# A change to a kernel

A Trainium2 kernel in Tile. Each change is traced through the code before it is run; then its result is given, and at the end why.

## The inputs

From the reference program:

~~~python
D_MODEL = 1024
BATCH = 1
SEQ = 256
DEPTH = 2
N_MIXERS = 2
N_RG_LAYERS = (DEPTH + 1) // 2
N_NSA_LAYERS = DEPTH // 2
RMS_EPS = 1e-6
D_FF = 4 * D_MODEL
D_RNN = D_MODEL
RG_BLOCKS = 4
RG_BLOCK_W = D_RNN // RG_BLOCKS
CONV_W = 4
RG_C = 8.0
N_HEADS = 16
HEAD_DIM = D_MODEL // N_HEADS
N_KV_GROUPS = 4
HEADS_PER_GROUP = N_HEADS // N_KV_GROUPS
CMP_LEN = 32
CMP_STRIDE = 16
CMP_RATIO = CMP_LEN // CMP_STRIDE
SLC_LEN = 64
N_SELECT = 16
WINDOW = 512
Q_BLOCK = 128
Q_COLS = N_HEADS * HEAD_DIM
KV_COLS = N_KV_GROUPS * HEAD_DIM
GATE_COLS = 3 * N_HEADS
NSA_IN_COLS = Q_COLS + 6 * KV_COLS + GATE_COLS
ALIBI_MAX = 8.0
NEG_INF = -1e30
FORCE_BONUS = 1e4
CHUNK = 64
N_A = DEPTH // 2
N_B = DEPTH - N_A
ALPHA = (2.0 * DEPTH) ** 0.25
BETA = (8.0 * DEPTH) ** -0.25
A_HEAD_DIM = 64
A_HEADS = D_MODEL // A_HEAD_DIM
LORA_W = 64
LORA_A = 64
LORA_G = 128
GN_EPS = 64e-5
B_HEAD_DIM = 64
B_HEADS = D_MODEL // (2 * B_HEAD_DIM)
SUBLN_EPS = 1e-5
REL_BUCKETS = 32
REL_MAX_DIST = 128
def setup_inputs(seed=0):
    out = dict(first_inputs(seed))
    for name, value in second_inputs(seed + 1).items():
        if name != "x":
            out[name + "_2"] = value
    return out
def setup_inputs(seed=0):
    import zlib
    import numpy as np
    out = dict(_drawn_inputs(seed))
    spreads = {}
    factors = {'norm_mix': 4.052,
     'norm_final': 2.861,
     'rg_b_a': 8.0,
     'rg_b_x': 8.0,
     'nsa_b_gate': 51.377,
     'nsa_pe_k': 60.474,
     'nsa_pe_v': 39.862,
     'a_w1_2': 5.345,
     'a_w2_2': 5.247,
     'a_a0_2': 6.697,
     'a_lnx_g_2': 16.612,
     'a_lnx_b_2': 44.118,
     'b_lam_2': 3.976,
     'b_subln_g_2': 5.523,
     'norm_ffn': 3.864}
    for name, (base, spread) in spreads.items():
        noise = np.random.default_rng([zlib.crc32(name.encode()), seed]).standard_normal(out[name].shape)
        drawn = base * np.exp(spread * noise) if base else spread * noise
        out[name] = __import__('jax').numpy.asarray(drawn.astype(out[name].dtype))
    for name, factor in factors.items():
        out[name] = (out[name] * factor).astype(out[name].dtype)
    return out
~~~

## The kernel

This version passes the check below. Parts that the changes do not touch are left out, as marked.

~~~python
import math
from contextlib import ExitStack
import concourse.bass as bass
import concourse.tile as tile
from concourse import mybir
from concourse.masks import make_identity
from concourse._compat import with_exitstack
F32 = mybir.dt.float32
F32R = mybir.dt.float32r
AF = mybir.ActivationFunctionType
ALU = mybir.AluOpType
AX = mybir.AxisListType
PSUM = bass.MemoryType.PSUM
P = 128
D = 1024
NT = D // P
# ... lines 17 to 19 left out
_VECS = [
    ("norm_mix0", 8), ("norm_ffn0", 8), ("norm_mix1", 8), ("norm_ffn1", 8), ("norm_final", 8),
    ("conv_w", 32), ("conv_b", 8), ("b_a", 8), ("b_x", 8), ("lam", 8),
    ("b_gate", 1), ("mu", 48), ("w0", 8), ("a0", 8), ("k_k", 8), ("k_a", 8), ("r_k", 8),
# ... lines 24 to 33 left out
NA, SC = 8, range(8)
# ... lines 35 to 40 left out
LAMBDA_INIT = 0.8 - 0.6 * math.exp(-0.3)
DECAY = math.exp(-0.5)
# ... lines 43 to 52 left out
class Net:
    def __init__(self, ctx, tc, T):
        self.ctx, self.tc, self.nc, self.T = ctx, tc, tc.nc, T
# ... lines 56 to 81 left out
    def v(self, name, j):
        o, w = _VOFF[name]
        return self.vec[:, o + j : o + j + 1]
# ... lines 85 to 97 left out
        return self.ps.tile([P, 512], F32, tag="bank", name="bank")
    def chain(self, *ops):
        last = {}
        for op in ops:
            e = op.ins.engine
            if e in last:
                self.tc.add_manual_dep(op.ins, last[e].name,
                                       mybir.DependencyInfo(mybir.DependencyClass.NoSync, mybir.DependencyReason.DATA),
                                       reason="issue order")
# ... lines 107 to 109 left out
        bank = self.bank()
# ... lines 111 to 134 left out
    def mm3(self, out, w, cols, xh, xl, start, stop):
        mm = self.nc.tensor.matmul
        wh, wl = w[0][:, cols], w[1][:, cols]
        mm(out, lhsT=wh, rhs=xh, start=start, stop=False, skip_group_check=True)
        mm(out, lhsT=wh, rhs=xl, start=False, stop=False, skip_group_check=True)
        mm(out, lhsT=wl, rhs=xh, start=False, stop=stop, skip_group_check=True)
    def pair(self, src, xh, xl, w=None, late=False, between=None):
        bank = self.bank()
# ... lines 143 to 150 left out
    def add_pair(self, bank, w, xh, xl, ks, late=False):
        xh, xl = self.ktiles(xh), self.ktiles(xl)
        wh, wl = w
        terms = [(0, wh, xh), (1, wh, xl), (2, wl, xh)]
        order = [(k, m, t) for k in ks for m in range(2) for t in terms]
        if late:
            order.sort(key=lambda o: o[2][0] == 1)
        left = [len(order) // 2] * 2
        for i, (k, m, (_, a, x)) in enumerate(order):
# ... lines 160 to 164 left out
    def stream(self, srcs, w=None, urgent=(), shared={}, after={}):
        srcs = list(enumerate(srcs))
        w = w or self.weights(srcs.pop(0)[1])
        while w:
            nxt = None
            if srcs:
                n, src = srcs.pop(0)
                with self.tc.high_priority() if n in urgent else ExitStack():
                    nxt = self.weights(src, shared.get(n), after=after.get(n, ()),
                                       copy=self.nc.vector if n in urgent else None)
            yield w
            w = nxt
    def split(self, src, hi, lo, eng=None):
        return (self.nc.scalar.activation(hi, src, AF.Copy),
                (eng or self.nc.vector).tensor_sub(lo, src, hi.bitcast(F32)))
    def split_all(self, X):
        hi, lo = self.B(F32R), self.B(F32R)
        for b in range(4):
            s = slice(2 * b, 2 * b + 2)
            self.split(X[:, s], hi[:, s], lo[:, s])
        return hi, lo
    def gain_split(self, X, j, g, hi, lo):
        nc = self.nc
        return [nc.scalar.activation(hi[:, j], X[:, j], AF.Copy, scale=self.v(g, j)),
                nc.vector.scalar_tensor_tensor(lo[:, j], X[:, j], self.v(g, j), hi[:, j].bitcast(F32),
                                               op0=ALU.mult, op1=ALU.subtract)]
# ... lines 191 to 198 left out
        bank = self.bank()
# ... lines 200 to 202 left out
    def inverse_rms(self, bank, eps=None):
# ... lines 204 to 206 left out
        self.fence2 = (nc.scalar.activation(sd, bank[:, :S], AF.Sqrt, bias=eps if eps is not None else self.eps_rms),
                       nc.vector.reciprocal(rb[:, 0], sd))
        return rb.to_broadcast([P, 2, S]), rb
    def load(self, g=None, src=None):
# ... lines 211 to 213 left out
        if src is not None:
            w = self.raw.tile([P, 2048], F32, tag="raw", name="raw")
            wh = self.hi.tile([P, 2048], F32R, tag="hi", name="whi")
            wl = self.lo.tile([P, 2048], F32R, tag="lo", name="wlo")
# ... lines 218 to 227 left out
        for b in range(4):
# ... lines 229 to 231 left out
            self.split(w[:, c], wh[:, c], wl[:, c], nc.vector if b == 3 else nc.gpsimd)
        for b in range(4):
            self.square_acc(X, b, acc)
        return X, (hi, lo, acc), (wh, wl)
# ... lines 236 to 274 left out
    def warm(self, f, after):
        t = self.mid.tile([1, 1], F32, tag="warm", name="warm", bufs=1)
        return self.nc.scalar.activation(t, after, f, scale=0.0)
    def layer_norm(self, X, l, n, srcs=None):
        split = srcs is not None
# ... lines 280 to 298 left out
        def add(n, src, first=False, last=False):
            return mm(sums[n], lhsT=self.ones, rhs=src, start=first, stop=last, skip_group_check=True)
        def take(i, bank):
# ... lines 302 to 304 left out
            if i == 0:
                Y, spare = self.B(), self.B()
                ad, aq = spare[:, 0:2], spare[:, 2:4]
                if split:
                    w0 = self.weights(srcs[0])
                nc.vector.scalar_tensor_tensor(Y[:, s], X[:, s], ALPHA, bank, op0=ALU.mult, op1=ALU.add)
                if split:
# ... lines 312 to 318 left out
                self.chain(nc.scalar.activation(pivot, sums[0], AF.Copy, scale=4.0),
                           nc.scalar.activation(Y[:, 6:8], X[:, 6:8], AF.Copy, scale=ALPHA))
                for t in pairs[1:3]:
                    nc.vector.scalar_tensor_tensor(Y[:, t], X[:, t], ALPHA, wide(pivot), op0=ALU.mult, op1=ALU.subtract)
# ... lines 323 to 325 left out
            elif i < 3:
# ... lines 327 to 331 left out
                if i == 2:
                    nc.vector.tensor_add(ad[:, 0], ad[:, 0], ad[:, 1])
                    on_pool.append(nc.gpsimd.tensor_add(aq[:, 0], aq[:, 0], aq[:, 1]))
                    if split:
# ... lines 336 to 344 left out
            if split:
# ... lines 346 to 350 left out
        def end():
            if split:
# ... lines 353 to 355 left out
            add(0, ad[:, 0], first=True)
            for j in range(2):
                add(0, Y[:, 6 + j], last=j == 1)
            add(1, aq[:, 0], first=True)
            for j in range(2):
                add(1, sq[:, j], last=j == 1)
            if split:
# ... lines 363 to 376 left out
            if split:
# ... lines 378 to 380 left out
            do(nc.scalar.activation(sd, sd, AF.Sqrt, bias=self.eps_ln))
# ... lines 382 to 384 left out
            if split:
                on_pool.extend(self.cut_lo(w, h, nc.gpsimd) for w, h in ((w1, 1), (w2, 0), (w2, 1)))
            rb = self.mid.tile([P, S], F32, tag="rb", name="rb", bufs=2)
            if split:
                lo = self.B(F32R)
                cs = [spare[:, (4 + j) % 7] for j in range(NT)]
                def shift(j):
                    do(nc.scalar.activation(cs[j], sd, AF.Copy, scale=self.v(b, j)))
                shift(0)
                do(nc.vector.reciprocal(rb, sd))
                fix = self.M(tag="sq", bufs=2)[0:64]
                do(nc.scalar.activation(fix[0:32, 1], copy[0:32], AF.Copy, scale=-1.0))
# ... lines 397 to 399 left out
                for j in range(NT):
                    do(nc.vector.scalar_tensor_tensor(Y[:, j], Y[:, j], self.v(g, j), cs[j], op0=ALU.mult, op1=ALU.add))
# ... lines 402 to 421 left out
            do(nc.vector.reciprocal(rb, sd))
            for s in pairs:
                do(nc.vector.tensor_mul(Y[:, s], Y[:, s], wide(rb)))
                j = s.start
                nc.scalar.activation(Y[:, j], Y[:, j], AF.Identity, scale=self.v(g, j), bias=self.v(b, j))
                j += 1
                do(nc.vector.tensor_scalar(Y[:, j], Y[:, j], self.v(g, j), self.v(b, j), op0=ALU.mult, op1=ALU.add))
# ... lines 429 to 431 left out
    def mlp_core(self, xh, xl, up, down, acc=None, rb=None, first=None, take=None, more=False):
# ... lines 433 to 436 left out
        def part(c, w, uh, ul, b, by_tile=False):
            order = [(kt, 2 * b + i) for kt in range(2) for i in range(2)]
            if by_tile:
                order.sort(key=lambda t: t[1])
            for kt, m in order:
# ... lines 442 to 444 left out
        def hidden(bank, after=()):
            u = self.M(tag="t")
            uh, ul = self.M(F32R, tag="uh", bufs=2), self.M(F32R, tag="ul", bufs=2)
            ops = (nc.vector.scalar_tensor_tensor(u, bank, 0.0, rb, op0=ALU.max, op1=ALU.mult),
                   nc.scalar.activation(u, u, AF.Square), *self.split(u, uh, ul))
# ... lines 450 to 479 left out
    def lru_const(self):
# ... lines 481 to 486 left out
        nc.scalar.activation(y, y, AF.Exp, scale=-1.0)
        nc.vector.tensor_scalar_add(z, y, 2.0)
        nc.vector.reciprocal(z, z)
        nc.vector.tensor_mul(z, z, y)
        nc.vector.tensor_mul(z2, z, z)
        nc.vector.tensor_scalar(acc, z2, 1.0 / 19, 1.0 / 17, op0=ALU.mult, op1=ALU.add)
# ... lines 493 to 496 left out
        nc.vector.tensor_scalar(z, lam, -1.0, 0.0, op0=ALU.mult, op1=ALU.max)
        nc.vector.scalar_tensor_tensor(acc, acc, 2.0, z, op0=ALU.mult, op1=ALU.add)
        nc.vector.tensor_scalar_mul(cv, acc, -8.0)
        self.lru_c = cv
    def rglru(self, hi, lo, acc, w0):
        nc, T = self.nc, self.T
        sm = self.sm
# ... lines 504 to 508 left out
        def conv(q):
# ... lines 510 to 516 left out
            for j in (2 * q, 2 * q + 1):
                nc.scalar.activation(xb[:, j], cpad[:, j, 3:], AF.Identity, scale=tap(3, j), bias=self.v("conv_b", j))
            for j in (2 * q, 2 * q + 1):
                for n in range(3):
                    did.append(nc.vector.scalar_tensor_tensor(xb[:, j], cpad[:, j, n : n + S], tap(n, j), xb[:, j],
                                                              op0=ALU.mult, op1=ALU.add))
            dve.extend(did)
            self.split(xb[:, s], xbh[:, s], xbl[:, s])
        def gate(q):
            for w, b, dst in ((wa, "b_a", r), (wx, "b_x", i)):
                bank = self.bank()
                for k in range(2):
                    for m in range(2):
                        c = q * 512 + k * 256 + m * P
                        self.mm3(bank[:, m * S : (m + 1) * S], w, slice(c, c + P),
                                 xbh[:, 2 * q + k], xbl[:, 2 * q + k], k == 0 and m == 0, k == 1)
                for m in range(2):
                    j = 2 * q + m
                    act.append(nc.scalar.activation(dst[:, j], bank[:, m * S : (m + 1) * S], AF.Sigmoid,
                                                    bias=self.v(b, j)))
            for j in (2 * q, 2 * q + 1):
                act.append(nc.scalar.activation(th[:, j], r[:, j], AF.Tanh, scale=self.lru_c[:, j : j + 1]))
        def scan():
            for q in range(4):
                for j in (2 * q, 2 * q + 1):
                    act.append(nc.scalar.activation(r[:, j], r[:, j], AF.Exp, scale=self.lru_c[:, j : j + 1]))
                s = pairs[q]
                a2 = self.M(tag="t")
                nc.gpsimd.tensor_mul(a2, r[:, s], r[:, s])
                nc.gpsimd.tensor_mul(i[:, s], i[:, s], xb[:, s])
                nc.vector.scalar_tensor_tensor(th[:, s], a2, 1.0, th[:, s], op0=ALU.add, op1=ALU.mult)
            for q in range(4):
                act.append(nc.scalar.activation(th[:, pairs[q]], th[:, pairs[q]], AF.Sqrt, scale=-1.0))
        def states(q):
            s = pairs[q]
            nc.vector.tensor_mul(i[:, s], i[:, s], th[:, s])
            for j in (2 * q, 2 * q + 1):
                nc.vector.tensor_tensor_scan(th[:, j], r[:, j], i[:, j], 0.0, op0=ALU.mult, op1=ALU.add)
        def branch(q):
            bank = self.pair(None, hi, lo, next(ws))
            nc.vector.tensor_mul(yg[:, pairs[q]], bank, rb)
        hh, hl = self.B(F32R), self.B(F32R)
        def gelu(q):
            act.append(nc.scalar.activation(yg[:, pairs[q]], yg[:, pairs[q]], AF.Gelu_apprx_tanh))
        def gated(q):
            s = pairs[q]
            nc.vector.tensor_mul(th[:, s], th[:, s], yg[:, s])
            self.split(th[:, s], hh[:, s], hl[:, s])
        act, dve = [], []
        pairs = [slice(2 * q, 2 * q + 2) for q in range(4)]
        ws = self.stream([T["rg_in"][n] for n in (0, 5, 6, 7)] + [T["rg_wa"], T["rg_wx"]]
                         + [T["rg_in"][n] for n in (1, 2, 3)] + [T["rg_out"][n] for n in range(4)], w0, (7, 8),
                         {**{n: (nc.vector, nc.gpsimd) for n in range(1, 7)}, 9: (nc.gpsimd, nc.gpsimd)})
        conv(0)
        self.rel_rows()
        self.lru_const()
        self.diff_lambda()
        branch(0)
        for q in (1, 2, 3):
            conv(q)
            if q == 1:
                act.append(self.warm(AF.Sigmoid, cpad[0:1, 2, 3:4]))
        wa, wx = next(ws), next(ws)
        for q in range(4):
            gate(q)
        scan()
        self.rel_spread()
        branch(1)
        branch(2)
        for q in range(4):
            states(q)
            if q == 1:
                branch(3)
            gelu(q)
            gated(q)
        self.chain(*act, *dve)
        out = [self.bank() for _ in range(4)]
        first = [next(ws), next(ws)]
        for ks in (range(6), range(6, NT)):
            for n in range(2):
                self.add_pair(out[n], first[n], hh, hl, ks)
        for n, w in enumerate(ws):
            self.add_pair(out[2 + n], w, hh, hl, range(NT))
# ... lines 600 to 605 stand in the diff
        def norm():
            nonlocal rb, rt
            rb, _ = self.rms(acc)
            bank = self.bank()
            for tt in range(2):
                for m in range(2):
                    mm(bank[:, tt : tt + 1], lhsT=acc[:, m, tt * P : (tt + 1) * P],
                       rhs=self.ones[:, 0:1], start=tt == 0 and m == 0, stop=m == 1, skip_group_check=True)
            rt = sm.tile([P, 2], F32, name="rt")
# ... lines 615 to 621 stand in the diff
            nc.gpsimd.memset(z[:, 4], 0.0)
            nc.scalar.dma_start(z[:, 4, 0:16], T[pe])
            for A in range(2):
                src = slice(64 * A, 64 * A + 64)
                for par in range(2):
                    nc.vector.tensor_mul(z[64 * par : 64 * par + 64, A:4:2], bank[src, :, par::2],
                                         rb[src, :, par::2])
            return z
        def compress(z, w1):
            bank = self.bank()
            o = bank[0:64, 0:75]
            for i in range(16):
# ... lines 634 to 650 stand in the diff
        def compress_k(hid):
            w2 = sm.tile([64, 2, 64], F32, name="w2k")
            for a in range(2):
                nc.scalar.dma_start(w2[:, a], T["nsa_w2k"])
            bank = self.bank()
            o = bank[:, 0:64].rearrange("p (g n) -> p g n", g=4)
            mm(o, lhsT=w2.rearrange("p a j -> p (a j)"), rhs=hid, start=True, stop=True)
            nc.vector.tensor_copy(kc[:, :, 0], o)
            nc.vector.tensor_sub(kc[:, :, 1], o, kc[:, :, 0].bitcast(F32))
        def compress_v(hid):
            w2 = sm.tile([64, 64], F32, name="w2v")
            nc.scalar.dma_start(w2, T["nsa_w2v"])
            rep = sm.tile([64, 4, 4, 16], F32, name="rep")
            nc.vector.tensor_copy(rep, hid.rearrange("p g (o n) -> p g o n", o=1).to_broadcast([64, 4, 4, 16]))
            bank = self.bank()
            for s2 in range(2):
                o = bank[:, s2 * 64 : s2 * 64 + 64]
                mm(o, lhsT=rep[:, 2 * s2 : 2 * s2 + 2].rearrange("p g h n -> p (g h n)"), rhs=w2,
                   start=s2 == 0, stop=True, skip_group_check=True)
            vc = sm.tile([P, 2, 1, 64], F32, name="vc")
            nc.vector.tensor_copy(vc, bank[:, 0:128].rearrange("p (s o d) -> p s o d", s=2, o=1))
            heads = self.c("heads").rearrange("p (h o) -> p h o", o=1).to_broadcast([P, 8, 64])
            for s2 in range(2):
                nc.vector.tensor_mul(vb[:, s2].rearrange("p a (h d) -> p (a h) d", d=64),
                                     vc[:, s2].to_broadcast([P, 8, 64]), heads)
        half = [slice(0, 64), slice(64, 128)]
        Kh, Kl = (self.B(F32R).rearrange("p a s -> p (a s)").rearrange("p (g b s) -> p g b s", g=4, b=2)
                  for _ in range(2))
        def keys(br):
            bank = self.pair(None, hi, lo, next(w), late=rb is None)
            if rb is None:
                norm()
            K = sm.tile([P, 4, S], F32, tag="a", name="K", bufs=NA)
            for A in range(2):
                r, o = half[A], half[1 - A]
                nc.vector.tensor_mul(K[r, A::2], bank[r], rb[r])
                nc.scalar.activation(K[o, A::2], K[r, A::2], AF.Copy)
            nc.scalar.activation(Kh[:, :, br], K, AF.Copy)
            nc.gpsimd.tensor_sub(Kl[:, :, br], K, Kh[:, :, br].bitcast(F32))
        V = vv[:, :D].rearrange("p (b t c) -> p b t c", b=2, t=2)
        def values(br):
            bank = self.bank()
            for _ in self.tokens_steps(next(w), hi, lo, bank):
                pass
            for tt in range(2):
# ... lines 696 to 703 stand in the diff
                mm(o, lhsT=wh[:, k], rhs=hi[:, k], start=k == 0, stop=False)
                mm(o, lhsT=wh[:, k], rhs=lo[:, k], start=False, stop=False)
# ... lines 706 to 719 stand in the diff
        for A in range(2):
            nc.gpsimd.memset(low[half[1 - A], A : A + 1], 1.0)
        def queries(c):
            bank = self.pair(None, hi, lo, next(w))
            x, h = (sm.tile([P, 2, 2, S], F32, tag="a", name=n, bufs=NA) for n in ("qx", "qh"))
            h = h.bitcast(F32R)
            for A in range(2):
                r, o = half[A], half[1 - A]
                for i in range(2):
                    nc.vector.scalar_tensor_tensor(x[r, A, i], bank[r, i], -0.125 / SLOPE[4 * c + 2 * i + A], rb[r, i],
                                                   op0=ALU.mult, op1=ALU.mult)
                nc.scalar.activation(x[o, A], x[r, A], AF.Copy)
                nc.scalar.activation(h[:, A], x[:, A], AF.Copy, scale=low[:, A : A + 1])
                nc.gpsimd.tensor_sub(Q[A][:, 2 * c : 2 * c + 2], x[:, A], h[:, A].bitcast(F32))
        dist = self.c("dist")
        pct = sm.tile([P, 2, S], F32, name="pct")
        dist_c, mask_c, slopes = self.c("dist_c"), self.c("mask_c"), self.c("slopes")
        bs = []
        def compressed_scores(c):
            if c == 0:
                bs.extend([self.bank(), self.bank()])
            for m in (2 * c, 2 * c + 1):
                for tt in range(2):
                    for A in range(2):
                        o = tt * S + m * 32
                        mm(bs[A][:, o : o + 32], lhsT=Q[A][:, m, tt * P : (tt + 1) * P], rhs=kc[:, m // 2],
                           start=m == 0 and tt == 0, stop=True, skip_group_check=True)
        def compressed():
            sc = sm.tile([P, 2, HQ, 16], F32, name="sc_c")
            st = sm.tile([P, 2, HQ], F32, name="st_c")
            up = lambda t: t.rearrange("p t (h o) -> p t h o", o=1).to_broadcast([P, 2, HQ, 16])
            over = lambda t, h: t.rearrange("p (t o n) -> p t o n", t=2, o=1).to_broadcast([P, 2, h, 16])
            for A in range(2):
                v = bs[A].rearrange("p (t h i n) -> p i t h n", t=2, i=2, n=16)
                nc.vector.tensor_sub(sc[:, :, A::2], over(dist_c, 8), v[:, 0])
                nc.vector.tensor_sub(sc[:, :, A::2], sc[:, :, A::2], v[:, 1])
            nc.vector.tensor_reduce(st, sc, op=ALU.max, axis=AX.X)
            nc.vector.tensor_sub(sc, sc, up(st))
            nc.gpsimd.tensor_mul(sc, sc, up(slopes.rearrange("p (t h) -> p t h", t=2)))
            nc.scalar.activation(sc, sc, AF.Exp)
            nc.gpsimd.tensor_mul(sc, sc, over(mask_c, HQ))
            nc.vector.tensor_reduce(st, sc, op=ALU.add, axis=AX.X)
            nc.vector.tensor_scalar_max(st, st, 1e-30)
            nc.vector.reciprocal(st, st)
            nc.vector.tensor_mul(st, st, gate[:, :, :, 0])
            nc.vector.tensor_mul(sc, sc, up(st))
            return sc
        def compressed_flip(sc):
            bank = self.bank()
            for s2 in range(2):
                for tt in range(2):
                    nc.tensor.transpose(bank[:, s2 * S + tt * P : s2 * S + (tt + 1) * P],
                                        sc[:, tt, 8 * s2 : 8 * s2 + 8].rearrange("p h n -> p (h n)"), self.ident)
            nc.vector.tensor_copy(pct.rearrange("p a s -> p (a s)"), bank)
        def scores(m):
            g = m // 2
            bs = [self.bank(), self.bank(), self.bank()]
            for A in range(2):
                for k in (Kh, Kl):
                    mm(bs[A], lhsT=Q[A][:, m, P:], rhs=k[:, g], start=k is Kh, stop=k is Kl)
            for A in range(2):
                for k in (Kh, Kl):
                    mm(bs[2][:, A * S : A * S + S], lhsT=Q[A][:, m, 0:P], rhs=k[:, g, :, 0:P],
                       start=A == 0 and k is Kh, stop=k is Kl, skip_group_check=True)
            return bs
        def softmax(m, bs):
            st = sm.tile([P, 2, 2, 2, 2], F32, tag="st", name="st", bufs=4)
            ps = []
            for A in range(2):
                h = 2 * m + A
                pp = sm.tile([P, 3 * S], F32, tag="a", name="pp", bufs=NA)
                p1 = pp[:, 0 : 2 * S].rearrange("p (b k) -> p b k", b=2)
                p0 = pp[:, 2 * S :].rearrange("p (b k) -> p b k", b=2)
                v1 = bs[A].rearrange("p (b k) -> p b k", b=2)
                v0 = bs[2][:, A * S : A * S + S].rearrange("p (b k) -> p b k", b=2)
                for tt, v, p, b in ((1, v1, p1, dist), (0, v0, p0, dist[:, P:])):
                    for br in range(2):
                        mx, z = (st[:, i, tt, A, br : br + 1] for i in range(2))
                        nc.vector.tensor_tensor_reduce(out=p[:, br], in0=v[:, br], in1=b, scale=SLOPE[h], scalar=3e38,
                                                       op0=ALU.add, op1=ALU.min, accum_out=mx)
                        nc.scalar.activation(p[:, br], p[:, br], AF.Exp, bias=mx, scale=-1.0, accum_out=z)
# ... lines 801 to 803 left out
            nc.vector.reciprocal(w, w)
            nc.vector.tensor_mul(w, w, gate[:, :, 2 * m : 2 * m + 2, 1:3])
# ... lines 806 to 848 left out
        def end(m):
# ... lines 850 to 854 left out
            self.split(O.rearrange("p (a s) -> p a s", a=2), oh[:, m - 1 : m + 1], ol[:, m - 1 : m + 1])
# ... lines 856 to 858 left out
        gf = gates()
        zk = paired("nsa_pek")
        gate_rows(gf)
# ... lines 862 to 912 left out
    def small_weights(self, name, r, c, eng=None):
# ... lines 914 to 916 left out
        self.split(w, h, l, eng)
        return h, l
    def lora_in(self, w, cols, x, o, first=True):
        mm = self.nc.tensor.matmul
        wh, wl = (t[:, :D].rearrange("p (k j) -> p k j", k=NT)[:, :, cols] for t in w)
        for k in range(NT):
            mm(o, lhsT=wh[:, k], rhs=x[0][k], start=first and k == 0, stop=False, skip_group_check=True)
            mm(o, lhsT=wh[:, k], rhs=x[1][k], start=False, stop=False, skip_group_check=True)
            mm(o, lhsT=wl[:, k], rhs=x[0][k], start=False, stop=k == NT - 1, skip_group_check=True)
    def lora_out(self, w, src):
        mm = self.nc.tensor.matmul
        wh, wl = w
        sh, sl = src
        for b in range(4):
            bank = self.bank()
            for m in range(2):
                c = slice((2 * b + m) * P, (2 * b + m + 1) * P)
                o = bank[:, m * S : (m + 1) * S]
                mm(o, lhsT=wh[:, c], rhs=sh, start=m == 0, stop=False, skip_group_check=True)
                mm(o, lhsT=wh[:, c], rhs=sl, start=False, stop=False, skip_group_check=True)
                mm(o, lhsT=wl[:, c], rhs=sh, start=False, stop=True, skip_group_check=True)
            yield 2 * b, bank.rearrange("p (m s) -> p m s", m=2)
    def rwkv_core(self, X, zh, zl, acc, take):
        nc, T, tc = self.nc, self.T, self.tc
        mm = nc.tensor.matmul
        sm = self.sm
# ... lines 943 to 963 left out
        for n in range(2):
            self.split(mixed[:, n], l1[0][:, n], l1[1][:, n])
# ... lines 966 to 969 left out
        for n in ("mu", "k_a"):
            o, w = _VOFF[n]
            one_minus[n] = sm.tile([P, w], F32, name="om_" + n)
            nc.vector.tensor_scalar(one_minus[n], self.vec[:, o : o + w], -1.0, 1.0, op0=ALU.mult, op1=ALU.add)
# ... lines 974 to 988 left out
        order = [*self.fence2, nc.scalar.activation(warm, cen[0:1, 0:1], AF.Sigmoid)]
        for k in range(NT):
            lora_step(k)
        def operand(m, eng=None):
            h = pm.tile([P, 2, S], F32R, tag="mh", name="mh", bufs=5)
            l = pm.tile([P, 2, S], F32R, tag="ml", name="ml", bufs=5)
            self.split(m, h, l, eng)
            return h, l
        def mix_pair(i, b, pool=False, did=[]):
            m = pm.tile([P, 2, S], F32, tag="mix", name="mix", bufs=2)
            for j in range(2):
                t = 2 * b + j
                rest = one_minus["mu"][:, 8 * i + t : 8 * i + t + 1]
                did.append(nc.gpsimd.tensor_scalar_mul(m[:, j], X[:, t], rest) if pool else
                           nc.scalar.activation(m[:, j], X[:, t], AF.Copy, scale=rest))
                did.append(nc.vector.scalar_tensor_tensor(m[:, j, 1:], X[:, t, : S - 1], self.v("mu", 8 * i + t), m[:, j, 1:],
                                                          op0=ALU.mult, op1=ALU.add))
# ... lines 1006 to 1009 left out
        def hidden():
            u = self.M(tag="sq", bufs=2)
            order.append(nc.vector.tensor_mul(u, lora, rb))
            order.append(nc.vector.tensor_add(u[:, 0, 1:], u[:, 0, 1:], u[:, 1, : S - 1]))
            order.append(nc.scalar.activation(u[half[0], 0], u[half[0], 0], AF.Tanh))
            order.extend(self.split(u[:, 0], *hid))
        xk = [self.B(F32R), self.B(F32R)]
        hid = [pm.tile([P, S], F32R, name="hid" + n) for n in "hl"]
        def normalize(b):
            order.append(nc.vector.tensor_mul(X[:, pairs[b]], X[:, pairs[b]], rb))
        for b, s in enumerate(pairs):
            for n in ((0, 1), (2,), (3,), ())[b]:
                normalize(n)
            m = mix_pair(2, b, did=order)
            order.extend(self.split(m, xk[0][:, s], xk[1][:, s]))
            if b == 0:
                hidden()
                wk.append(self.weights(T["a_w_k"][1], pool2, after=order))
        self.chain(*order)
# ... lines 1029 to 1031 left out
        def keys(c, bank=None):
            bank = self.pair(None, *xk, w=wk[c]) if bank is None else bank.rearrange("p (m s) -> p m s", m=2)
            sq = sqs[c] = self.M(tag="sq", bufs=2)
            squares[:] = [nc.scalar.activation(sq[:, j], bank[:, j], AF.Square, scale=self.v("k_k", 2 * c + j))
# ... lines 1036 to 1040 left out
        def inverse(nrm):
            inv = pm.tile([P, S], F32, name="inv")[:16]
            done = (nc.scalar.activation(inv, nrm[0:16, :S], AF.Sqrt),
                    nc.vector.tensor_scalar_max(inv, inv, 1e-12),
                    nc.vector.reciprocal(inv, inv))
            self.chain(*squares, *done)
            return inv, done
        def normalized(b, inv):
# ... lines 1049 to 1055 left out
            for m in range(2):
                j = 2 * b + m
                nc.vector.scalar_tensor_tensor(t[:, m], k2[:, j], self.v("k_k", j), bank[:, m * S : (m + 1) * S],
                                               op0=ALU.mult, op1=ALU.mult)
            nc.vector.tensor_mul(Bt[:, s], Bt[:, s], t)
            nc.vector.tensor_mul(At[:, s, 1:], E[:, s, : S - 1], t[:, :, 1:])
            nc.vector.tensor_scalar_mul(At[:, s, 0::P], t[:, :, 0::P], math.exp(CENTER))
# ... lines 1063 to 1069 left out
        for j0, bank in self.lora_out([t[half[0], 0] for t in l2], [t[half[0]] for t in hid]):
            s = slice(j0, j0 + 2)
            for m in range(2):
                nc.scalar.activation(cum[:, j0 + m], bank[:, m], AF.Sigmoid, bias=self.v("w0", j0 + m))
            nc.vector.tensor_tensor_scan(flat(cum[:, s]), keep, flat(cum[:, s]), 0.0, op0=ALU.mult, op1=ALU.add)
        for j0, bank in self.lora_out([t[half[1], 0] for t in l2], [t[half[1]] for t in hid]):
            for m in range(2):
                nc.scalar.activation(a[:, j0 + m], bank[:, m], AF.Sigmoid, bias=self.v("a0", j0 + m))
# ... lines 1078 to 1087 left out
        for s in pairs:
            nc.scalar.activation(En[:, s], cum[:, s], AF.Exp, scale=DECAY, bias=cen[:, 1:2])
            nc.gpsimd.tensor_mul(Bt[:, s], a[:, s], En[:, s])
            nc.scalar.activation(E[:, s], cum[:, s], AF.Exp, scale=-DECAY, bias=cen[:, 0:1])
        nc.gpsimd.tensor_scalar_mul(end, E[:, :, P - 1 : P], math.exp(-CENTER))
# ... lines 1093 to 1137 left out
        def prefetch(c, after=()):
# ... lines 1139 to 1176 left out
        for b, s in enumerate(pairs):
            for j in range(2 * b, 2 * b + 2):
                op = nc.scalar.activation(a[:, j], a[:, j], AF.Identity, scale=self.v("k_a", j),
                                          bias=one_minus["k_a"][:, j : j + 1])
# ... lines 1181 to 1187 left out
        for c in range(4):
# ... lines 1189 to 1194 left out
            for j in range(2):
                nc.scalar.activation(r[:, j], bank[:, j], AF.Copy, scale=self.v("r_k", 2 * c + j))
            nc.gpsimd.tensor_mul(k2[:, s], k2[:, s], r)
        gw = self.small_weights("a_g1", P, D, nc.gpsimd)
        mixed, split = [], []
        xg = []
        for b in range(4):
            m = mix_pair(5, b, did=mixed)
            h, l = (pm.tile([P, 2, S], F32R, tag=tag, name=tag, bufs=5) for tag in ("mh", "ml"))
            split.extend(self.split(m, h, l, None if b else nc.gpsimd))
            xg.append((h, l))
        xg = tiles(xg)
        def gate():
# ... lines 1208 to 1210 left out
            nc.scalar.activation(tg, o, AF.Sigmoid)
            sg = [sm.tile([P, S], F32R, name="sg" + n) for n in "hl"]
            self.split(tg, *sg)
# ... lines 1214 to 1226 left out
        def apply(bank, G, src, start, stop=False):
# ... lines 1228 to 1244 left out
        def group_norm(c, i, yb, eng):
# ... lines 1246 to 1250 left out
            nc.vector.tensor_reduce(mu, heads(yb), op=ALU.add, axis=AX.X)
# ... lines 1252 to 1254 left out
            nc.vector.tensor_reduce(var, sq, op=ALU.add, axis=AX.X)
            nc.scalar.activation(var, var, AF.Sqrt, bias=eps, scale=1.0 / 64)
            nc.vector.reciprocal(var, var)
# ... lines 1258 to 1270 left out
        def solve(c, i, e):
# ... lines 1272 to 1278 left out
            nc.scalar.activation(flat(sa[i][r]), xbk[r], AF.Copy, scale=-1.0)
# ... lines 1280 to 1288 left out
        sg = gate()
        order = [*(op for s in steps[:19] for op in s), *mixed[0:8], *(op for s in steps[19:23] for op in s), *split[2:4],
                 *mixed[8:12], *(op for s in steps[23:26] for op in s), received[3], *split[4:6], *mixed[12:16], *split[6:8],
# ... lines 1292 to 1295 left out
        for e in range(2):
            nc.gpsimd.memset(te[quarter[2 * e + 1]], 0.0)
            q = quarter[2 * e]
            order.append(nc.vector.transpose(out=te[q].rearrange("p u c -> p c u"), in_=ti[q].rearrange("p i c -> p c i")))
        self.chain(*order)
# ... lines 1301 to 1420 left out
        def gated(i):
            for b in (2 * i, 2 * i + 1):
# ... lines 1423 to 1430 left out
                self.split(g, oh[:, s], ol[:, s])
# ... lines 1432 to 1447 left out
    def half_product(self, w, i, out, xh, xl):
        order = [(k, m) for k in range(4) for m in range(4)]
        if i:
            order.sort(key=lambda t: t[1])
        for k, m in order:
# ... lines 1453 to 1457 left out
    def tokens_steps(self, w, hi, lo, bank):
        mm = self.nc.tensor.matmul
        hi, lo = self.ktiles(hi), self.ktiles(lo)
        for k in range(NT):
            wh, wl = w[0][:, k * S : (k + 1) * S], w[1][:, k * S : (k + 1) * S]
            for tt in range(2):
                t = slice(tt * P, (tt + 1) * P)
                o = bank[:, tt * S : (tt + 1) * S]
                mm(o, lhsT=hi[k][:, t], rhs=wh, start=k == 0 and tt == 0, stop=False, skip_group_check=True)
                mm(o, lhsT=hi[k][:, t], rhs=wl, start=False, stop=False, skip_group_check=True)
                mm(o, lhsT=lo[k][:, t], rhs=wh, start=False, stop=k == NT - 1, skip_group_check=True)
            yield
    def tokens(self, src, hi, lo, dst, scale=None):
        nc = self.nc
        w = self.weights(src)
        bank = self.bank()
        for _ in self.tokens_steps(w, hi, lo, bank):
            pass
        for tt in range(2):
            nc.scalar.activation(dst[:, tt], bank[:, tt * S : (tt + 1) * S], AF.Copy,
                                 **({} if scale is None else {"scale": scale[:, tt : tt + 1]}))
    def rel_rows(self):
        nc, T, sm = self.nc, self.T, self.sm
# ... lines 1481 to 1484 left out
        bank = self.bank()
        nc.tensor.matmul(bank[0:8, :NREL], lhsT=rel, rhs=oh, start=True, stop=True)
        self.row = row = sm.tile([8, NREL], F32, name="row")
        nc.scalar.activation(row, bank[0:8, :NREL], AF.Copy, scale=-1.0)
# ... lines 1489 to 1495 left out
        nc, T, sm = self.nc, self.T, self.sm
# ... lines 1497 to 1503 left out
    def diff_lambda(self):
        nc, T, sm = self.nc, self.T, self.sm
# ... lines 1506 to 1510 left out
        nc.vector.tensor_reduce(sv, pr, op=ALU.add, axis=AX.X)
        nc.scalar.activation(sv, sv, AF.Exp)
# ... lines 1513 to 1515 left out
    def diff(self, hi, lo, rb, first, take):
        nc, T = self.nc, self.T
        mm = nc.tensor.matmul
        sm = self.sm
# ... lines 1520 to 1536 left out
        def softmax(h, ba):
            pp = sm.tile([P, 2, 3 * P], F32, tag="pp", name="pp", bufs=4)
            st = sm.tile([P, 2, 2, 2], F32, tag="st", name="st", bufs=4)
            bias = self.dbias[:, h]
            sl = (slice(S, S + P), bias[:, P:]), (slice(0, S), bias)
            for tt in (1, 0):
                q, bb = sl[tt]
                for a in range(2):
                    m, z, p = st[:, 0, tt, a : a + 1], st[:, 1, tt, a : a + 1], pp[:, a, q]
                    nc.vector.tensor_tensor_reduce(out=p, in0=ba[a][:, q], in1=bb, scale=1.0, scalar=3e38,
                                                   op0=ALU.add, op1=ALU.min, accum_out=m)
                    nc.scalar.activation(p, p, AF.Exp, bias=m, scale=-1.0, accum_out=z)
            w = sm.tile([P, 2, 2], F32, tag="w", name="w", bufs=4)
            nc.vector.reciprocal(w, st[:, 1])
            nc.vector.tensor_scalar_mul(w[:, :, 1], w[:, :, 1], self.lam)
            for tt in (1, 0):
                q = sl[tt][0]
                nc.vector.tensor_scalar_mul(pp[:, 1, q], pp[:, 1, q], w[:, tt, 1:2])
                nc.vector.scalar_tensor_tensor(pp[:, 0, q], pp[:, 0, q], w[:, tt, 0:1], pp[:, 1, q],
                                               op0=ALU.mult, op1=ALU.subtract)
# ... lines 1557 to 1574 left out
        def subln(hs):
            n = hs.stop - hs.start
            nc.scalar.activation(ss[:, hs], ss[:, hs], AF.Sqrt, bias=eps, scale=1.0 / P)
            nc.vector.reciprocal(ss[:, hs], ss[:, hs])
            for h in range(hs.start, hs.stop, 2):
# ... lines 1580 to 1586 left out
                nc.scalar.activation(oh[:, h : h + 2], v, AF.Copy, scale=sub)
                nc.vector.scalar_tensor_tensor(ol[:, h : h + 2], v, sub, oh[:, h : h + 2].bitcast(F32),
                                               op0=ALU.mult, op1=ALU.subtract)
# ... lines 1590 to 1592 left out
        w = self.stream(srcs, first.weights[1])
# ... lines 1594 to 1597 left out
        def query(c):
# ... lines 1599 to 1602 left out
            nc.vector.scalar_tensor_tensor(Q[:, 2 * c : 2 * c + 2], bank, -0.125, self.wide(rb), op0=ALU.mult, op1=ALU.mult)
        def value(c):
# ... lines 1605 to 1607 left out
            for tt in range(2):
                nc.scalar.activation(Vt[:, tt, c * S : (c + 1) * S], bank[:, tt * S : (tt + 1) * S], AF.Copy,
                                     scale=rt[:, tt : tt + 1])
# ... lines 1611 to 1621 left out
        bank = self.bank()
# ... lines 1623 to 1658 left out
def build(ctx, tc, T, stages=STAGES):
# ... lines 1660 to 1726 left out
def _bucket_onehot():
# ... lines 1728 to 1732 left out
    large = 8 + (np.log(nf / f(8)) / f(math.log(16.0)) * f(8)).astype(np.int32)
# ... lines 1734 to 1746 left out
def layout(inp):
# ... lines 1748 to 1765 left out
    vec["b_gate"] = np.zeros((P, 1), np.float32)
    vec["b_gate"][: 3 * HQ, 0] = a["nsa_b_gate"][0]
# ... lines 1768 to 1770 left out
    out["nsa_in"] = _cols(w[:, :2560])
    out["nsa_gate"] = w[:, 2560:].reshape(NT, P, 48).transpose(1, 0, 2).reshape(P, NT * 48)
    out["nsa_out"] = _cols(a["nsa_w_out"][0])
# ... lines 1774 to 1822 left out
~~~

## The check

Each version is built for the chip and then run in the instruction-level simulator with its race detector on. The run must end, and the outputs must be finite and agree with the reference within bounds. A version can fail by a data race, a semaphore race, a deadlock, NaN or inf, wrong values, a read of memory that it has not written, or a refusal by the build. The simulator fills memory that was never written with NaN and refuses most reads of bytes that still belong to an earlier tile. Tile gives a tile its slot at its first write; tiles of one tag take their slots in the order in which the code first writes them, while other ready work may be reordered; a deadlock over slots is found when the kernel is built.

## Change 1, to the kernel above

~~~diff
--- before.py
+++ after.py
@@ -600,6 +600,7 @@
         return out
     def nsa(self, hi, lo, acc):
         nc, T = self.nc, self.T
+        SH = {n: (nc.vector, nc.gpsimd) for n in (2, 3, 4, 5)}
         mm = nc.tensor.matmul
         sm = self.sm
         rb = rt = None
@@ -615,7 +616,7 @@
             nc.scalar.activation(rt, bank[:, 0:2], AF.Sqrt, bias=self.eps_rms)
             nc.vector.reciprocal(rt, rt)
         order = (6, 0, 8, 4, 5, 1, 2, 3, 7, 9)
-        w = self.stream([T["nsa_in"][c] for c in order] + [T["nsa_out"][q] for q in range(4)])
+        w = self.stream([T["nsa_in"][c] for c in order] + [T["nsa_out"][q] for q in range(4)], shared=SH)
         def paired(pe):
             bank = self.pair(None, hi, lo, next(w))
             z = sm.tile([P, 5, P], F32, tag="a", name="z", bufs=NA)
@@ -634,17 +635,25 @@
                 mm(o, lhsT=w1[:, i], rhs=z[:, :, i : i + 113 : 8], start=i == 0, stop=i == 15)
             b = sm.tile([64, 1], F32, tag="b1", name="b1", bufs=2)
             nc.vector.tensor_copy(b, bank[0:64, 60:61])
-            hid = sm.tile([64, 4, 16], F32, tag="hid", name="hid", bufs=2)
-            nc.gpsimd.memset(hid, 0.0)
-            nc.scalar.activation(hid[:, :, 0:15], bank[0:64, 0:60].rearrange("p (g n) -> p g n", g=4),
-                                 AF.Gelu_apprx_tanh, bias=b)
-            return hid
+            x, u = (sm.tile([64, 4, 16], F32, tag="hid", name=n, bufs=4) for n in ("hid", "gel"))
+            nc.gpsimd.memset(x, 0.0)
+            nc.vector.tensor_scalar_add(x[:, :, 0:15], bank[0:64, 0:60].rearrange("p (g n) -> p g n", g=4), b)
+            nc.vector.tensor_mul(u, x, x)
+            nc.vector.tensor_scalar(u, u, 0.044715, 1.0, op0=ALU.mult, op1=ALU.add)
+            nc.vector.tensor_mul(u, u, x)
+            nc.scalar.activation(u, u, AF.Exp, scale=-2.0 * math.sqrt(2.0 / math.pi))
+            nc.vector.tensor_scalar_add(u, u, 1.0)
+            nc.vector.reciprocal(u, u)
+            nc.vector.tensor_mul(x, x, u)
+            return x
         w1 = {}
         for n in "kv":
             w1[n] = sm.tile([P, 16, 64], F32, tag="a", name="w1", bufs=NA)
             nc.sync.dma_start(w1[n], T["nsa_w1" + n].rearrange("p (i j) -> p i j", i=16))
         wg = sm.tile([P, NT, 48], F32, tag="a", name="wg", bufs=NA)
         nc.sync.dma_start(wg, T["nsa_gate"].rearrange("p (k j) -> p k j", k=NT))
+        wh, wl = (sm.tile([P, NT, 48], F32R, tag="a", name=n, bufs=NA) for n in ("wgh", "wgl"))
+        self.split(wg, wh, wl, nc.gpsimd)
         kc = sm.tile([P, 4, 2, 16], F32R, name="kc")
         vv = self.B().rearrange("p a s -> p (a s)")
         vb = vv[:, D:].rearrange("p (s a d) -> p s a d", s=2, a=4)
@@ -696,8 +705,6 @@
                 nc.scalar.activation(V[:, br, tt], bank[:, tt * S : (tt + 1) * S], AF.Copy, scale=rt[:, tt : tt + 1])
         gate = sm.tile([P, 2, HQ, 3], F32, name="gate")
         def gates():
-            wh, wl = (sm.tile([P, NT, 48], F32R, tag="a", name=n, bufs=NA) for n in ("wgh", "wgl"))
-            self.split(wg, wh, wl, nc.gpsimd)
             bank = self.bank()
             o = bank[0:48, 0:S]
             for k in range(NT):
@@ -706,14 +713,17 @@
                 mm(o, lhsT=wl[:, k], rhs=hi[:, k], start=False, stop=k == NT - 1)
             gf = sm.tile([48, S], F32, name="gf")
             nc.vector.tensor_mul(gf, o, rb[0:48, 0])
-            nc.scalar.activation(gf, gf, AF.Sigmoid, bias=self.v("b_gate", 0)[0:48])
+            nc.vector.tensor_scalar_add(gf, gf, self.v("b_gate", 0)[0:48])
             return gf
         def gate_rows(gf):
             bank = self.bank()
             for tt in range(2):
                 nc.tensor.transpose(bank[:, tt * 48 : tt * 48 + 48], gf[:, tt * P : (tt + 1) * P],
                                     self.ident[0:48, 0:48])
-            nc.vector.tensor_copy(gate.rearrange("p t h b -> p (t h b)"), bank[:, 0:96])
+            g = gate.rearrange("p t h b -> p (t h b)")
+            nc.scalar.activation(g, bank[:, 0:96], AF.Exp, scale=-1.0)
+            nc.vector.tensor_scalar_add(g, g, 1.0)
+            nc.vector.reciprocal(g, g)
         Q = [self.B(F32R), self.B(F32R)]
         low = sm.tile([P, 2], F32, name="low")
         nc.gpsimd.memset(low, 0.0)
~~~

### Trace

1. The hunks, in order.
- H1/H2: `SH` maps stream indices 2, 3, 4, 5 to `(nc.vector, nc.gpsimd)` and is passed as `shared=SH` to the NSA weight stream.
- H3: `compress` replaces `Gelu_apprx_tanh` by an explicit form: tiles `x`, `u` [64,4,16], tag "hid", bufs 2 to 4; reads `bank[0:64, 0:60]` and `b`; uses `Exp` and `reciprocal`.
- H4/H5: `wh, wl` (tag "a", bufs NA=8) and `self.split(wg, wh, wl, nc.gpsimd)` move from `gates()` to the body of `nsa`, directly after the `wg` load.
- H6: in `gates`, `Sigmoid` with bias becomes `tensor_scalar_add` of `b_gate` on `gf` [48,256].
- H7: in `gate_rows`, the copy from `bank[:, 0:96]` becomes `Exp(scale=-1)`, `+1`, `reciprocal` on `gate`.

2. H1/H2. In `stream`, `srcs = list(enumerate(srcs))`; with no `w`, entry 0 is popped first, and entries 1 to 13 call `self.weights(src, shared.get(n), ...)`. Indices 2 to 5 are the column blocks 8, 4, 5, 1 of `order`. The argument has the form that `rglru` builds, `(nc.vector, nc.gpsimd)`. It appears to choose engines for the hi/lo cut; the body of `weights` is left out, so nothing more is drawn from it. The order of `next(w)` is unaltered.

3. H4/H5, names and writers. `wg` is written by `nc.sync.dma_start(wg, ...)` on the line before. `split` writes `wh` on ScalarE and `wl` on GpSimd, both in SBUF, so GpSimd meets no PSUM operand. `gates()` reads `wh[:, k]`, `wl[:, k]` by closure. No printed nested function rebinds them at `nsa` level, and the first read comes after the split.

4. H4/H5, slots of tag "a". Question: can the earlier first write exhaust 8 slots? The new order of first writes is `w1["k"]`, `w1["v"]`, `wg`, `wgh`, `wgl`: five slots. `wg` is released after the split, leaving four. The old code already wrote the first three here; the change holds `wgh`, `wgl` from here until `gf = gates()`. Between the two points only the calls made before `gates()` matter. `gates` reads `rb`, which `norm()` sets inside `keys`, so at least one `keys(br)` precedes it and takes one `K` slot, freed after `Kh`, `Kl` are cut. `zk = paired(...)` follows `gates()`. Four held plus one or two `K` makes at most 6 of 8, not counting what other calls ahead of `gates()` take. Lines 856 to 858 are left out, three lines only, so a printed path to a cycle does not exist. After `gates()` the live set equals the old one.

5. H3, slots and coverage. Two calls of `compress` make four tiles of tag "hid", with bufs=4, so each has its own slot; each is 64×4 = 256 bytes per partition. `nc.gpsimd.memset(x, 0.0)` writes all of `x`; the add overwrites columns 0 to 14; `tensor_mul(u, x, x)` writes all of `u` before any read. The add has one PSUM tensor input and an SBUF pointer scalar `b`, all starting at partition 0. Column 15: x=0, u=0, then 1, then 0, exp(0)=1, 2, 0.5, and x·0.5=0, as before.

6. H3, arithmetic. gelu(x) = 0.5x(1+tanh(y)) = x/(1+exp(-2y)) with y = sqrt(2/π)·x(1+0.044715x²). The code forms `u = (0.044715·x²+1)·x`, then `Exp` with scale -2·0.79788 = -1.5958. The identity holds.

7. H3, range. Question: does `Exp` overflow? fp32 tops out at 3.4e38, so exp overflows above 88.72. That needs -1.5958·u > 88.72, so u < -55.6. For x=-10, u = -10·(1+4.47) = -54.7, just inside. For x=-10.1, u = -10.1·5.561 = -56.2, over. For x=-15 the argument is 1.5958·165.9 = 265. Any pre-activation under about -10.06 therefore writes +inf into `u`. The following `+1` keeps inf, `reciprocal` gives 0, and `x·0` gives -0, which is the right limit; the final value is finite, but inf stands in `u` for two instructions.

8. How large is x? It is the compress product plus `b`, the positional term in column 60 (`z[:, 4, 0:16]` holds `T[pe]`). The sum runs over 16 matmuls × 128 partitions = 2048 terms = CMP_LEN 32 × HEAD_DIM 64.
- The tokens come from a normalised input with `norm_mix` scaled by 4.052. The base draw is not printed. With gains near 1 and fan-in scaled weights, k and v have spread near 4, and so does their product with `w1`.
- `nsa_pe_k` is scaled by 60.474 and `nsa_pe_v` by 39.862. A base of 0.02 gives 1.2 and 0.8; a base of 0.1 gives 6 and 4.
- The spread of x is then about 4.1 to 7.3. At 4.2, -10.06 is 2.4 sigma, a tail of 0.8%. Each call has 64×60 = 3840 values, so about 30 overflow per call; at 7.3 several hundred do.
Even at a spread of 3 (3.35 sigma, 0.04%) the two calls expect about three such values. The overflow depends on data only and occurs on every schedule.

9. H6/H7, layout and algebra. The bias is added while the 48 gate columns lie on partitions, matching `self.v("b_gate", 0)[0:48]`. The transposes fill `bank[:, 0:48]` and `bank[:, 48:96]`, and the activation reads exactly `0:96`; `g` has 2×16×3 = 96 columns. 1/(1+exp(-g)) is the sigmoid, and it commutes with the transpose. ScalarE now reads the bank in place of VectorE; Tile orders that read after both transposes by the tile dependency.

10. H7, range. Overflow needs g < -88.72. `nsa_b_gate` is scaled by 51.377 over 48 entries, plus a projection of spread near 4. With a base of 0.01 to 0.1 the bias has spread 0.5 to 5, far from -88. With a base near 1 the spread is 51 and about two of 48 entries overflow. The base is not printed; this site is possible, not established.

11. Activation tables. `Exp` now sits between `Sqrt` in `norm` and the softmax exps. The Trainium skill's page "ScalarE: Activation LUTs" states that the compiler places a table load before each activation that needs one, so only timing moves.

12. Weighing. Names, shapes, slots and operand memories close in steps 2 to 5 and 9, and the formulas match the reference functions. The remaining fault is the unbounded `nc.scalar.activation(u, u, AF.Exp, scale=-2.0 * math.sqrt(2.0 / math.pi))`, which by step 8 very likely yields +inf for the scaled inputs, independent of schedule; the gate exp of step 10 ranks below it, and a slot deadlock in the omitted lines lower still. The outputs would recover through `reciprocal`, so a pass remains if only final outputs are inspected or the unprinted base scales are small. Since inf on the way counts as a failure, the forecast is inf in `u` in `compress`.

Verdict before the run: it produces NaN or inf (chance of passing: 30 in 100).

### Result

The version produced NaN or inf.

~~~text
NonfiniteError: dt.float32@gel_3704_set:[[64, 64], [1, 64]]_acted has 35 nonfinite elements, 0.8544921875%
~~~

## Trying a fix

Steps 7 and 8 found it: `gel` is `u`, [64, 4, 16], seen after the `Exp` write; 35 of 4096 elements is 0.8545%. A repair that keeps `Exp` must bound the exponent from above before it. The gate `Exp` of step 10 has the same open range, so it gets a floor too.

~~~diff
--- before.py
+++ after.py
@@ -642,4 +642,5 @@
             nc.vector.tensor_scalar(u, u, 0.044715, 1.0, op0=ALU.mult, op1=ALU.add)
             nc.vector.tensor_mul(u, u, x)
+            nc.vector.tensor_scalar_max(u, u, -50.0)
             nc.scalar.activation(u, u, AF.Exp, scale=-2.0 * math.sqrt(2.0 / math.pi))
             nc.vector.tensor_scalar_add(u, u, 1.0)
@@ -715,4 +716,5 @@
             nc.vector.tensor_mul(gf, o, rb[0:48, 0])
             nc.vector.tensor_scalar_add(gf, gf, self.v("b_gate", 0)[0:48])
+            nc.vector.tensor_scalar_max(gf, gf, -80.0)
             return gf
         def gate_rows(gf):
~~~

With `u` at least -50 the exponent is at most 79.8, and with `gf` at least -80 it is at most 80; both exponentials stay near 1e34 to 1e35, and their reciprocals stay normal fp32 numbers. The floors alter results only by negligible amounts and take no new slot. The remaining risk is a fault that the early stop hid, such as one in the left-out `weights` body under `SH`; it looks moderate to small. Chance of passing: 84 in 100.

The patched version passed the check.

The run confirms that a floor under `u` ends the non-finite values in `gel`, and that with both floors in place no other fault shows in this check; the patched version was not run on a chip. The patch cures the overflow rather than quieting the check, since `Exp` now gets a bounded argument. It gives up no part of the change and adds one VectorE instruction at each site. The `gf` floor was not tested alone, so its need is not proven.

## Why change 1 failed

The deciding rule comes from the check: outputs must be finite, and the message shows that a non-finite activation output is refused at once, before `+1` and `reciprocal` act. Before the change no `Exp` stood here: `Gelu_apprx_tanh` and `Sigmoid` did the work. Harm on a chip is unclear: 1/inf = 0 would give the right limit, but neither that reciprocal nor exp past its range was run there.

The trace in hindsight. The forecast was right. Step 7 decided it: its threshold, x near -10.06, recomputes. Step 8 rested on guessed base scales, yet its "about 30 overflow per call" at spread 4.2 lies close to the 35 reported. Step 2 rested on the left-out `weights`, step 4 on left-out lines around `gates()`. The result settles the doubt of step 12: intermediates are inspected. The patched version keeps `SH`, the moved split and `bufs=4` and passes, which clears the slot doubt in this check. Step 10's gate overflow stays open, since the patched version clamps it.

To carry over. When a Gelu or Sigmoid activation is rewritten as `Exp` plus `reciprocal`, compute the input at which the scaled `Exp` argument passes 88.72 and compare it with the spread of the scaled inputs; the check refuses the inf at the activation's output even if a later reciprocal would remove it.
